# A change to a kernel

A Trainium2 kernel in raw Bass. Each change is traced through the code before it is run; then its result is given, and at the end why.

## The inputs

From the reference program:

~~~python
D_MODEL = 1024
BATCH = 1
SEQ = 256
DEPTH = 1
HEAD_DIM = 64
SWA_HEADS = 8
SWA_KV_HEADS = 2
SWA_GROUP = SWA_HEADS // SWA_KV_HEADS
WINDOW = 128
DIFF_HEADS = 4
DIFF_VDIM = 2 * HEAD_DIM
BLOCK = 128
D_FF = 2816
CONV_WIDTH = 3
RMS_EPS = 1e-6
NEG_INF = -1e30
SWA_Q = SWA_HEADS * HEAD_DIM
SWA_KV = SWA_KV_HEADS * HEAD_DIM
DIFF_QK = DIFF_HEADS * 2 * HEAD_DIM
DIFF_V = DIFF_HEADS * DIFF_VDIM
IN_COLS = SWA_Q + 2 * SWA_KV + 2 * DIFF_QK + DIFF_V + 2 * D_MODEL
MEM_LEN = 256
CONV_CH = 512
CONV_GROUPS = 8
MOBA_HEADS = 8
MOBA_HEAD_DIM = 64
MOBA_WIDTH = MOBA_HEADS * MOBA_HEAD_DIM
MOBA_BLOCK = 256
MOBA_TOPK = 3
MOBA_QCHUNK = 16
MEM_HEADS = 4
MEM_HEAD_DIM = 128
MEM_WIDTH = MEM_HEADS * MEM_HEAD_DIM
N_BRANCH = 3
IN_SPLITS = [CONV_CH, CONV_CH, CONV_CH, MOBA_WIDTH, MOBA_WIDTH, MOBA_WIDTH, MEM_WIDTH,
             D_MODEL, D_MODEL, D_MODEL]
IN_COLS_2 = sum(IN_SPLITS)
FFN_CONV_WIDTH = 3
EPS = 1e-6
_drawn_inputs = setup_inputs
def setup_inputs(seed=0):
    out = dict(first_inputs(seed))
    for name, value in second_inputs(seed + 1).items():
        if name != "x":
            out[name + "_2"] = value
    return out
def setup_inputs(seed=0):
    import zlib
    import numpy as np
    out = dict(_drawn_inputs(seed))
    spreads = {}
    factors = {'norm1_g': 8.0,
     'swa_sinks': 10.855,
     'diff_lambda': 2.778,
     'diff_subln_g': 8.0,
     'norm2_g': 6.901,
     'conv_b': 8.0,
     'g_mix_2': 3.044,
     'b_gate_2': 8.0,
     'conv_b_2': 24.376,
     'moba_q_gain_2': 32.643,
     'moba_k_gain_2': 31.266,
     'g_mem_2': 8.0,
     'memq_gain_2': 8.0,
     'memk_gain_2': 8.0,
     'g_ffn_2': 15.069,
     'ffn_conv_b_2': 21.249}
    for name, (base, spread) in spreads.items():
        noise = np.random.default_rng([zlib.crc32(name.encode()), seed]).standard_normal(out[name].shape)
        drawn = base * np.exp(spread * noise) if base else spread * noise
        out[name] = __import__('jax').numpy.asarray(drawn.astype(out[name].dtype))
    for name, factor in factors.items():
        out[name] = (out[name] * factor).astype(out[name].dtype)
    return out
~~~

## The kernel

This version passes the check below. Parts that the changes do not touch are left out, as marked.

~~~python
from contextlib import ExitStack
import numpy as np
import concourse.bass as bass
from concourse import mybir
ALU = mybir.AluOpType
ACT = mybir.ActivationFunctionType
F32 = mybir.dt.float32
F32R = mybir.dt.float32r
I32 = mybir.dt.int32
AX_X = mybir.AxisListType.X
P = 128
D = 1024
KT = D // P
S = 256
NT = S // P
UNIT = 2048
RAW, SPLIT = 4, 4
AHEAD = SPLIT - 1
F = 2816
FJ = F // 256
HD = 64
EPS = 1e-6
BIG = 3e32
LAM_INIT = 0.8 - 0.6
# ... lines 25 to 32 left out
def build_plan():
    plan = []
    w = 0
    def weights(n):
        nonlocal w
# ... lines 38 to 54 stand in the diff
FFN_HEAD = [("a", 0), ("g", 0), ("a", 1), ("g", 1), ("d", 0), ("a", 2)]
STEPS = 4
# ... lines 57 to 69 left out
ITEM_NO.update({("diff", i): 4 + i for i in range(4)})
ITEM_NO.update({("moba", i): 8 + i for i in range(4)})
# ... lines 72 to 78 stand in the diff
    STAT[_name] = (N_STAT, NT * (_tiles * _heads or 1))
    N_STAT += STAT[_name][1]
BCAST = 256
def unit_banks(w):
    for first, n in ((BR1, 4), (BR2, 6)):
        if first <= w < first + n:
            b = 2 * ((w - first) % 4)
            return (b, b + 1)
# ... lines 87 to 94 stand in the diff
        e = "x1" if WO1 <= w < FFN1 else "x5" if WO2 <= w < FFN2 else "dve" if on_dve else "act"
        counts[e] += 1
        done[w] = (e, counts[e])
        before[w] = {last_in[b] for b in unit_banks(w) if b in last_in}
# ... lines 99 to 108 left out
MADE_IDENT, MADE_EPS, MADE_MATRICES, MADE_DIST, MADE_ALL = 2, 3, 9, 11, 18
def two_blocks(nc, t, out):
    ctx = ExitStack()
    with ctx:
        base = [(nc.sbuf_base + 63) // 64 * 64]
        def place(name, shape, dt, at=None):
            n = int(np.prod(shape[1:])) * 4
            where = base[0] if at is None else at
            if at is None:
                base[0] += (n + 63) // 64 * 64
            return nc.alloc_sbuf_tensor_at(name, shape, dt, offset=where), where
        raw, _ = place("raw", [P, RAW, UNIT], F32)
        whi, _ = place("whi", [P, SPLIT, UNIT], F32R)
        wlo, _ = place("wlo", [P, SPLIT, UNIT], F32R)
        x, _ = place("x", [P, KT, S], F32)
        hhi, _ = place("hhi", [P, KT, S], F32R)
# ... lines 125 to 132 stand in the diff
        pt, pt_at = place("pt", [P, 2, 512], F32)
        dist_i, _ = place("dist_i", [P, 384], I32, at=pt_at)
        lam_in, _ = place("lam_in", [P, 4, HD], F32, at=pt_at + 2048)
        dist_swa, _ = place("dist_swa", [P, 384], F32)
        dist_diff, _ = place("dist_diff", [P, 384], F32)
        causal, _ = place("causal", [P, 384], F32)
        vec, _ = place("vec", [P, NV], F32)
        ident, _ = place("ident", [P, P], F32)
        mean_d, _ = place("mean_d", [P, P], F32)
        mean_128, _ = place("mean_128", [P, P], F32)
        mean_64, _ = place("mean_64", [P, P], F32)
        small, _ = place("small", [P, 256], F32)
        std, _ = place("std", [P, N_STAT], F32)
        rstd, _ = place("rstd", [P, N_STAT], F32)
        _, scratch_at = place("scratch", [P, 24, S], F32)
        ada = [place(f"ada{i}", [P, D], F32, at=a + 8 * S * 4)[0] for i, a in enumerate((y_at, ylo_at))]
        gate, _ = place("gate", [P, 24, S], F32, at=scratch_at)
        tmp, _ = place("tmp", [P, KT, S], F32, at=scratch_at + 16 * S * 4)
        conv_c, _ = place("conv_c", [P, 4, S], F32, at=scratch_at + 12 * S * 4)
        conv_t, _ = place("conv_t", [P, 4, S], F32, at=scratch_at + 8 * S * 4)
        conv_u, _ = place("conv_u", [P, 4, S + 2], F32, at=scratch_at + 19 * S * 4)
        sq_lo, _ = place("sq_lo", [P, KT, S], F32, at=scratch_at)
        sq_mid, _ = place("sq_mid", [P, KT, S], F32, at=scratch_at + 8 * S * 4)
        fa, _ = place("fa", [P, 2, 2, S + 2], F32, at=scratch_at)
        fc, _ = place("fc", [P, 2, 2 * S], F32, at=scratch_at + 5 * 1024)
        fg, _ = place("fg", [P, 2, 2 * S], F32, at=scratch_at + 9 * 1024)
        fp, _ = place("fp", [P, 2, 2 * S], F32, at=scratch_at + 13 * 1024)
        cw, _ = place("cw", [P, 2, 4, 2], F32)
        fhi, _ = place("fhi", [P, 2, 2 * S], F32R, at=y_at)
        flo, _ = place("flo", [P, 2, 2 * S], F32R, at=y_at + 4096)
        ps = ctx.enter_context(nc.psum_tensor("ps", [P, 8, 512], F32))
        def f32(ap):
            return ap.bitcast(F32)
        mg = proj
        QA, KA, QD, KD = 0, (4, 13), 5, 9
        Q2, K2, QM = 0, 4, 8
        mod = small[:, 0:48]
        gs1, gs2 = small[:, 48:56], small[:, 56:64]
        half_bg = small[:, 64:88]
        cs = small[:, 88:96]
        csig = small[:, 96:104]
        sinks = small[:, 104:112]
        nmax, rsum, rinv = small[:, 112:116], small[:, 116:120], small[:, 120:124]
        neglam = small[:, 124:125]
        lam_d, lam_e, lam_s = small[:, 126:128], small[:, 128:130], small[:, 130:131]
        gdiff, gmq, gmemq = small[:, 131:132], small[:, 132:133], small[:, 133:134]
        eps = small[:, 134:135]
        one, eps_root = small[:, 135:136], small[:, 140:141]
        rlam = small[:, 136:138]
        def col(name, i=0, n=1):
            c = COLUMN[name] + i
            return vec[:, c:c + n]
        sems = {}
        def sem(name):
            if name not in sems:
                sems[name] = ctx.enter_context(nc.semaphore(name))
            return sems[name]
# ... lines 190 to 192 left out
        gemm_done = sem("gemm_done")
# ... lines 194 to 201 stand in the diff
            array = t[("w_down", "w_down_2")[f] if kind == "d" else ("w_up", "w_up_2")[f]]
            return array.rearrange("u p n -> p u n")[:, bass.ds(j + (FJ if kind == "g" else 0), 1), :]
        block = ctx.enter_context(nc.Block())
        FF = [FFN1, FFN2]
        @block.sync
        def _(sp):
            def load(r, src, it=0):
                if r >= RAW:
                    sp.wait_ge(raw_done, it * BODY + (r - RAW + 1))
# ... lines 211 to 216 stand in the diff
                    load(r, t["w_ada"][n])
                elif not 0 <= c < 3 * FJ:
# ... lines 219 to 227 left out
            for u in range(4):
                sp.wait_ge(sem("x6_ready"), u + 1)
                sp.dma_start(out[u], x[:, 2 * u:2 * u + 2, :].rearrange("p a b -> p (a b)")).then_inc(sem("stored"), 16)
            sp.wait_ge(sem("stored"), 16 * 4)
# ... lines 232 to 237 left out
                ins.then_inc(sem("const_made"), 1)
                pool.wait_ge(sem("const_made"), n)
# ... lines 240 to 260 left out
            assert n == MADE_ALL
# ... lines 262 to 273 stand in the diff
                if w >= NW:
                    return
                r = RAW_OF[("w", w)]
                act.wait_ge(landed[r % RAW], it * (16 * BODY // RAW) + 16 * (r // RAW + 1))
                if w >= SPLIT:
                    act.wait_ge(gemm_done, it * BODY + (w - SPLIT + 1))
                copy(whi[:, w % SPLIT, :], raw[:, r % RAW, :]).then_inc(hi_ready, 1)
            def square_all(src, dst, ready=None, first=0):
                for i in range(4):
                    if ready is not None:
                        act.wait_ge(ready, first + i + 1)
                    copy(dst[:, 2 * i:2 * i + 2, :], src[:, 2 * i:2 * i + 2, :], ACT.Square).then_inc(sem("sq_ready"), 1)
            def root(name, preload=False):
                if preload:
                    copy(eps_root, eps, ACT.Sqrt)
# ... lines 289 to 301 stand in the diff
                copy(dst, src, func, **kw).then_inc(emptied["act"], 1)
            def pair(bank):
# ... lines 304 to 338 stand in the diff
                act.wait_ge(sem("max_ready"), n + 1)
                for m in range(2):
                    for q, (a, b) in enumerate(item_spans(kind)):
                        src = ps[:, SCORE_BANK + m, a - 1:b - 1] if kind == "mem" else probs[:, m, a:b]
# ... lines 343 to 345 left out
            def empty_pt(item):
                act.wait_ge(sem("pt_done"), ITEM_NO[item] + 1)
                w = 512 if item[0] == "mem" else 384
                copy(pt[:, 0, 0:w], ps[:, PT_BANKS[0], 0:w]).then_inc(sem("pt0_ready"), 1)
# ... lines 350 to 360 left out
            def attention(items, s):
# ... lines 362 to 365 left out
                if s in items:
# ... lines 367 to 372 stand in the diff
                    if kind == "qa":
                        empty(w, proj[:, QA + 2 * k:QA + 2 * k + 2, :], pair(bank), scale=HD ** -0.5)
                    elif kind == "kava":
                        act.wait_ge(gemm_done, w + 1)
# ... lines 377 to 409 left out
            def round_merged(k, half):
                for i in range(2):
                    act.wait_ge(sem("merged"), 4 * k + 2 * half + i + 1)
                    c = 4 * half + 2 * i
                    copy(hhi[:, c:c + 2, :], mg[:, c:c + 2, :], scale=0.5).then_inc(sem("mghi_ready"), 1)
            merge_and_project(BR1, 2, WO1, 0, 1)
# ... lines 416 to 422 stand in the diff
                def pad_a(c, j, b, it=0):
                    act.wait_ge(gemm_done, it * BODY + (w0 + c + 1))
# ... lines 425 to 428 left out
                    copy(fa[:, b, :, 2:S + 2], pair(ps[:, (0, 2)[b], :])).then_inc(sem(f"a_ready{f}"), 1)
                def activate(j, b, it=0):
# ... lines 431 to 433 left out
                    copy(fg[:, b, :], fc[:, b, :], func).then_inc(sem(f"act_done{f}"), 1)
                def round_product(j, b, it=0):
                    act.wait_ge(sem(f"glu_done{f}"), it * STEPS + (j + 1))
                    if j >= 2:
# ... lines 438 to 443 stand in the diff
                    if kind == "d" and j + 1 < FJ or kind == "a" and c == 2:
# ... lines 445 to 449 left out
                with act.Fori(0, FFN_LOOPS) as it:
                    for c, (kind, j) in enumerate(FFN_BODY):
# ... lines 452 to 465 stand in the diff
                    if kind in ("q", "k"):
                        act.wait_ge(gemm_done, w + 1)
                        copy(tmp[:, 2 * k:2 * k + 2, :], pair(bank), ACT.Square).then_inc(sem("qk_sq"), 1)
# ... lines 469 to 471 left out
                    elif kind == "qm":
                        c = 2 * (k - 6)
                        act.wait_ge(gemm_done, w + 1)
                        copy(conv_t[:, c:c + 2, :], pair(bank), ACT.Square).then_inc(sem("qm_sq"), 1)
# ... lines 476 to 499 left out
        def _(dve):
            V = nc.vector
            link_n = 0
            def link(ins):
                nonlocal link_n
                link_n += 1
                ins.then_inc(sem("dve_step"), 1)
                dve.wait_ge(sem("dve_step"), link_n)
            def pair(bank):
                return bank.rearrange("p (a b) -> p a b", a=2)
            def fold_ada(a):
# ... lines 511 to 515 left out
                src = raw[:, r % RAW, :].rearrange("p (a b) -> p a b", a=2)
# ... lines 517 to 524 left out
            def split_low(w, it=0):
                if w >= NW:
                    return
                r = RAW_OF[("w", w)]
                dve.wait_ge(hi_ready, it * BODY + (w + 1))
                if w >= SPLIT:
                    dve.wait_ge(gemm_done, it * BODY + (w - SPLIT + 1))
                V.tensor_tensor(wlo[:, w % SPLIT, :], raw[:, r % RAW, :], f32(whi[:, w % SPLIT, :]),
                                ALU.subtract).then_inc(raw_done, 1)
                r += 1
                while r < len(PLAN) and PLAN[r][0] == "ada":
                    fold_ada(PLAN[r][1])
                    r += 1
            def mods(m):
                dve.wait_ge(sem("mod_done"), m + 1)
                V.tensor_tensor(mod[:, 8 * m:8 * m + 8], ps[:, 7, MOD_COL + 8 * m:MOD_COL + 8 * m + 8],
                                col("b_ada", 8 * m, 8), ALU.add).then_inc(sem("mods_ready"), 1)
# ... lines 542 to 545 left out
            def invert(name):
                c, n = STAT[name]
                dve.wait_ge(sem(f"{name}_std"), 1)
                V.reciprocal(rstd[:, c:c + n], std[:, c:c + n]).then_inc(sem(f"{name}_rstd"), 1)
            def spread(name, i=0):
# ... lines 551 to 557 stand in the diff
                    if c >= 2:
                        e = c - 2
                        dve.wait_ge(sem("hhi_ready"), KT * k + e + 1)
                        if shift is None:
                            ins = V.tensor_tensor(hlo[:, e, :], tmp[:, e, :], f32(hhi[:, e, :]), ALU.subtract)
                        else:
                            ins = V.scalar_tensor_tensor(out=hlo[:, e, :], in0=tmp[:, e, :], scalar=shift[:, e:e + 1],
                                                         in1=f32(hhi[:, e, :]), op0=ALU.add, op1=ALU.subtract)
                        ins.then_inc(sem("hlo_ready"), 1)
            def norm_wide(k, name, src, gcol, shift=None):
                invert(name)
# ... lines 569 to 618 stand in the diff
                if kind == "mem":
                    dve.wait_ge(sem("scores_done"), n + 1)
                else:
# ... lines 622 to 630 left out
                    if n == 0:
                        dve.wait_ge(sem("const_made"), MADE_ALL)
# ... lines 633 to 638 left out
                for q, (a, b) in enumerate(item_spans(kind)):
                    src = ps[:, SCORE_BANK:SCORE_BANK + 2, a - 1:b - 1] if kind == "mem" else probs[:, :, a:b]
# ... lines 641 to 679 left out
            def attention(items, s):
                if s - 1 in items:
                    empty_pt(items[s - 1])
                if s in items:
                    scores(items[s])
# ... lines 685 to 690 stand in the diff
                    mods(MOD_SLOTS[s])
# ... lines 692 to 694 left out
                if s == 15:
                    for i in range(2):
                        r = spread("diff", i)
                        c = slice(QD + 2 * i, QD + 2 * i + 2)
                        V.scalar_tensor_tensor(out=proj[:, c, :], in0=proj[:, c, :], scalar=gdiff, in1=r,
                                               op0=ALU.mult, op1=ALU.mult).then_inc(sem("diff_out"), 1)
# ... lines 701 to 750 left out
            for u in range(4):
# ... lines 752 to 754 left out
                dve.wait_ge(gemm_done, w + 1)
                bank = ps[:, unit_banks(w)[0], :]
                for i in range(2):
                    c = 2 * u + i
                    ins = V.scalar_tensor_tensor(out=x[:, c, :], in0=bank[:, S * i:S * i + S],
                                                 scalar=mod[:, 16 + c:17 + c], in1=x[:, c, :], op0=ALU.mult, op1=ALU.add)
                ins.then_inc(sem("x1_ready"), 1)
# ... lines 762 to 768 stand in the diff
                conv_step = sem(f"conv_step{f}")
                V.memset(fa[:, :, :, 0:2].rearrange("p a b c -> p (a b) c"), 0.0).then_inc(sem("pads_ready"), 1)
                dve.wait_ge(sem("pads_ready"), f + 1)
                def convolve(j, b, it=0):
# ... lines 773 to 778 left out
                    for tap in range(3):
                        for c in range(2):
                            dst = fc[:, b, S * c:S * c + S]
                            src = fa[:, b, c, tap:tap + S]
# ... lines 783 to 792 left out
                def gate_it(c, j, b, it=0):
                    dve.wait_ge(sem(f"act_done{f}"), it * STEPS + (j + 1))
                    dve.wait_ge(gemm_done, it * BODY + (w0 + c + 1))
# ... lines 796 to 798 left out
                    V.tensor_tensor(flo[:, b, :], fp[:, b, :], f32(fhi[:, b, :]), ALU.subtract)\
                        .then_inc(sem(f"flo_ready{f}"), 1)
# ... lines 801 to 806 stand in the diff
                    if kind == "d" and j + 1 < FJ or kind == "a" and c == 2:
# ... lines 808 to 816 left out
                dve.wait_ge(gemm_done, w0 + 3 * FJ)
            ffn(0)
            for u in range(4):
                for i in range(2):
                    c = 2 * u + i
# ... lines 822 to 837 stand in the diff
                    for i in range(4):
                        r = spread("qk", i)
                        c = slice(2 * i, 2 * i + 2)
                        V.scalar_tensor_tensor(out=proj[:, c, :], in0=proj[:, c, :],
                                               scalar=gmq if i < 2 else col("moba_k_gain_2"), in1=r,
                                               op0=ALU.mult, op1=ALU.mult).then_inc(sem("qk_ready"), 1)
# ... lines 844 to 846 left out
                if s == 10:
                    for i in range(2):
                        r = spread("qm", i)
                        c = slice(QM + 2 * i, QM + 2 * i + 2)
                        V.scalar_tensor_tensor(out=proj[:, c, :], in0=proj[:, c, :], scalar=gmemq, in1=r,
                                               op0=ALU.mult, op1=ALU.mult).then_inc(sem("qm_ready"), 1)
# ... lines 853 to 861 left out
                if kind == "cb":
                    h = k - 12
                    dve.wait_ge(emptied["dve"], EVACUATED[w - 2][1])
                    for tap in range(3):
                        for i in range(2):
                            c = 2 * h + i
                            src, wt = conv_u[:, c, tap:tap + S], col("conv_w_2", 4 * tap + c)
# ... lines 869 to 899 left out
        def _(pe):
# ... lines 901 to 907 left out
            def begin(w):
                pe.wait_ge(raw_done, RAW_OF[("w", w)] + 1)
                for v in sorted(BANK_BEFORE.get(w, ())):
                    e, n = EVACUATED[v]
                    pe.wait_ge(emptied[e], n)
            def wt(ring, w, kt, c, n, width):
                return ring[:, w % SPLIT, kt * width + c:kt * width + c + n]
            def channels(w, i, width, ah, al, kts, ready=None, last=False, bank=None, it=0):
                b = unit_banks(w)[i // 2] if bank is None else bank
                for kt in range(kts):
                    if ready is not None:
                        pe.wait_ge(ready[0], ready[1] + kt + 1)
                    ins = three(ps[:, b, S * (i % 2):S * (i % 2) + S], wt(whi, w, kt, P * i, P, width),
                                wt(wlo, w, kt, P * i, P, width), ah[:, kt, :], al[:, kt, :], kt == 0, kt == kts - 1)
                if last:
                    ins.then_inc(gemm_done, 1)
            def positions(w, tt, c, n, out_, last=False):
                for kt in range(KT):
                    ins = three(out_, wt(whi, w, kt, c, n, 256), wt(wlo, w, kt, c, n, 256),
                                hhi[:, kt, P * tt:P * tt + P], hlo[:, kt, P * tt:P * tt + P], kt == 0, kt == KT - 1,
                                weights_move=True)
                if last:
                    ins.then_inc(gemm_done, 1)
            def both_channels(w, ready, bank=None):
                b = unit_banks(w)[0] if bank is None else bank
                for kt in range(KT):
                    pe.wait_ge(ready[0], ready[1] + (kt // ready[2]) + 1)
                    for i in range(2):
                        for n, (w_, a_) in enumerate(((whi, hhi), (whi, hlo), (wlo, hhi))):
                            ins = mm(ps[:, b, S * i:S * i + S], wt(w_, w, kt, P * i, P, 256), a_[:, kt, :],
                                     start=kt == 0 and i == 0 and n == 0, stop=kt == KT - 1 and n == 2,
                                     skip_group_check=True)
                ins.then_inc(gemm_done, 1)
            def statistics(name, src, ready):
                tiles, heads, bank, _ = NORMS[name]
                mean = mean_64[:, 0:P:64] if heads == 2 else (mean_128 if heads else mean_d)[:, 0:1]
                for c in range(tiles):
                    if c % 2 == 0:
                        pe.wait_ge(ready[0], ready[1] + c // 2 + 1)
                    for tt in range(NT):
                        if heads:
                            at = (c * NT + tt) * heads
                            ins = mm(ps[:, bank, at:at + heads], src[:, c, P * tt:P * tt + P], mean, start=True, stop=True)
                        else:
                            ins = mm(ps[:, bank, tt:tt + 1], src[:, c, P * tt:P * tt + P], mean,
                                     start=c == 0 and tt == 0, stop=c == KT - 1, skip_group_check=True)
                ins.then_inc(sem(f"{name}_mean"), 1)
            def broadcast(name):
                tiles, heads, _, bank = NORMS[name]
                at = STAT[name][0]
                pe.wait_ge(sem(f"{name}_rstd"), 1)
                for c in range(tiles if heads else 1):
                    for tt in range(NT):
                        b, to = (bank + c // 2, S * (c % 2)) if heads else (bank, BCAST)
                        rows = P // (heads or 1)
                        for h in range(heads or 1):
                            k = at + (c * NT + tt) * (heads or 1) + h
                            ins = mm(ps[rows * h:rows * h + rows, b, to + P * tt:to + P * tt + P],
                                     rstd[:, k:k + 1].to_broadcast([P, rows]), ident[:, :], start=True, stop=True)
                ins.then_inc(sem(f"{name}_spread"), 1)
            def norm_wide(name, n, src):
                statistics(name, src, (sem("sq_ready"), 4 * n))
                broadcast(name)
            def mod_sums(m):
                pe.wait_ge(raw_done, RAW_OF[("ada", 4 * m + 3)] + 1)
                if m:
                    pe.wait_ge(sem("mods_ready"), m)
                if MOD_PV.get(m):
                    pe.wait_ge(sem("yhi_ready"), MOD_PV[m])
                    pe.wait_ge(sem("ylo_ready"), min(4, MOD_PV[m]))
                for c in range(KT):
                    ins = mm(ps[:, 7, MOD_COL + 8 * m + c:MOD_COL + 8 * m + c + 1], ada[m % 2][:, P * c:P * c + P],
# ... lines 980 to 1002 stand in the diff
                n = ITEM_NO[item]
                if n:
                    pe.wait_ge(sem("exp_done"), n)
                if kind == "diff" and i == 0:
                    pe.wait_ge(emptied["act"], EVACUATED[WIN1 + 6][1])
                if kind == "swa" and i == 0:
                    pe.wait_ge(emptied["act"], EVACUATED[WIN1 + 2][1])
                if kind == "moba" and i == 0:
                    pe.wait_ge(sem("qk_ready"), 4)
                if kind == "mem" and i == 0:
                    pe.wait_ge(sem("qm_ready"), 2)
                    pe.wait_ge(sem("kmem_ready"), 2)
                for m in range(2):
# ... lines 1016 to 1024 left out
                    first = 256 if kind == "mem" else 128
# ... lines 1026 to 1088 left out
            for s in range(17):
# ... lines 1090 to 1095 left out
                def halves(i):
# ... lines 1097 to 1100 left out
                    elif kind == "kava":
                        for tt in range(2):
                            positions(w, tt, P, P, ps[:, b, S + P * tt:S + P * tt + P], last=tt == 1)
                    else:
# ... lines 1105 to 1113 stand in the diff
                    broadcast("diff")
            def branch(w, tile0, waits):
# ... lines 1116 to 1120 left out
            def project_merged(o0, k):
                for u in range(4):
                    begin(o0 + u)
                    if u == 0:
                        both_channels(o0, (sem("mglo_ready"), 4 * k, 2))
# ... lines 1126 to 1131 left out
            for u in range(4):
                branch(BR1 + u, 4 * (u % 2), [(sem("ylo_ready"), 4)] if u == 0 else [(sem("ydlo_ready"), 2)])
            project_merged(WO1, 0)
            norm_wide("two", 2, mg)
            def ffn(f):
                w0 = FF[f]
                def up(c, kind, j, it=0):
                    w = w0 + c
                    pe.wait_ge(raw_done, it * BODY + (RAW_OF[("w", w)] + 1))
                    if j >= 2:
# ... lines 1142 to 1148 stand in the diff
                    for i in range(2):
                        channels(w, i, 256, hhi, hlo, KT, last=i == 1, bank=bank)
                def down(c, j, it=0):
                    w = w0 + c
                    first = j == 0 and isinstance(it, int)
# ... lines 1154 to 1157 left out
                    for i in range(KT):
                        for kt in range(2):
                            ins = three(ps[:, 4 + i // 2, S * (i % 2):S * (i % 2) + S], wt(whi, w, kt, P * i, P, D),
                                        wt(wlo, w, kt, P * i, P, D), fhi[:, j % 2, S * kt:S * kt + S],
                                        flo[:, j % 2, S * kt:S * kt + S], first and i % 2 == 0 and kt == 0,
                                        j == FJ - 1 and kt == 1, skip_group_check=True)
# ... lines 1164 to 1169 stand in the diff
                for c, (kind, j) in enumerate(FFN_HEAD):
# ... lines 1171 to 1173 left out
                        slot_(len(FFN_HEAD) + c, kind, j, it)
# ... lines 1175 to 1182 stand in the diff
                b = unit_banks(w)[0]
# ... lines 1184 to 1188 left out
                if s == 0:
                    begin(w)
# ... lines 1191 to 1197 stand in the diff
                if s == 8:
                    pe.wait_ge(sem("qk_ready"), 4)
                    statistics("qm", conv_t, (sem("qm_sq"), 0))
                if s == 9:
                    broadcast("qm")
            for u in range(6):
                r = u % 3
                branch(BR2 + u, 4 * r, [[(sem("yclo_ready"), 2)], [(sem("ylo_ready"), 8)], [(sem("ylo_ready"), 10)]][r])
# ... lines 1206 to 1253 left out
~~~

## The check

Each version is built for the chip and then run in the instruction-level simulator with its race detector on. The run must end, and the outputs must be finite and agree with the reference within bounds. A version can fail by a data race, a semaphore race, a deadlock, NaN or inf, wrong values, a read of memory that it has not written, or a refusal by the build. The simulator fills memory that was never written with NaN and refuses most reads of bytes that still belong to an earlier tile.

## Change 1, to the kernel above

~~~diff
--- before.py
+++ after.py
@@ -38,17 +38,17 @@
         for _ in range(n):
             plan.append(("w", w))
             w += 1
-    after = {-1: (0, 1), 0: (2, 3), 1: (4,), 2: (5,), 3: (6, 7)}
-    after.update({5 + i: (8 + i,) for i in range(5)})
-    after.update({19 + i: (13 + i,) for i in range(7)})
-    after.update({29 + i: (20 + i,) for i in range(4)})
+    after = {-1: range(6), 0: (6, 7)}
+    after.update({1 + i: (8 + i,) for i in range(5)})
+    after.update({15 + i: (13 + i,) for i in range(7)})
+    after.update({FFN1 + i: (20 + i,) for i in range(4)})
     for i in range(-1, NW):
         if i >= 0:
             weights(1)
         plan.extend(("ada", a) for a in after.get(i, ()))
     raw_of = {e: r for r, e in enumerate(plan)}
     return plan, raw_of
-MEMKV, WIN1, BR1, WO1, FFN1 = 0, 4, 21, 25, 29
+WIN1, BR1, WO1, FFN1, MEMKV = 0, 17, 21, 25, 58
 WIN2, BR2, WO2, FFN2 = 62, 88, 94, 98
 NW = 131
 PLAN, RAW_OF = build_plan()
@@ -72,7 +72,7 @@
 ITEM_NO.update({("mem", i): 12 + i for i in range(2)})
 Y_TILE = {"swa": 0, "moba": 4}
 SCORE_BANK, PT_BANKS, PV_BANK, MOD_COL = 4, (3, 6), 7, 384
-NORMS = {"mem": (KT, 0, 3, 3), "one": (KT, 0, 6, 6), "two": (KT, 0, 3, 3), "final": (KT, 0, 3, 3), "mix": (KT, 0, 1, 1),
+NORMS = {"mem": (KT, 0, 3, 3), "one": (KT, 0, 6, 6), "two": (KT, 0, 3, 3), "final": (KT, 0, 3, 3), "mix": (KT, 0, 6, 6),
          "ffn2": (KT, 0, 3, 3), "memk": (4, 1, 4, 4), "diff": (4, 1, 4, 4), "qk": (8, 2, 4, 4), "qm": (4, 1, 6, 6)}
 STAT, N_STAT = {}, 0
 for _name, (_tiles, _heads, _, _) in NORMS.items():
@@ -87,8 +87,8 @@
     return (w % 3,)
 def build_evacuations():
     counts, done, last_in, before = {"act": 0, "dve": 0, "x1": 0, "x5": 0}, {}, {}, {}
-    for w in [*range(FFN1), *range(WIN2, FFN2)]:
-        if w == WIN2:
+    for w in [*range(FFN1), *range(MEMKV, FFN2)]:
+        if w == MEMKV:
             last_in = {}
         on_dve = (BR1 <= w < FFN1 or BR2 <= w < FFN2
                   or WIN2 <= w < BR2 and IN2[w - WIN2][0] in ("cx", "cb"))
@@ -125,8 +125,9 @@
         hlo, _ = place("hlo", [P, KT, S], F32R)
         proj, _ = place("proj", [P, 14, S], F32)
         vtok, _ = place("vtok", [P, NT, 640], F32)
-        kmem, _ = place("kmem", [P, 4, S], F32)
+        kmem, kmem_at = place("kmem", [P, 4, S], F32)
         vmem, _ = place("vmem", [P, NT, 512], F32)
+        mem, _ = place("mem", [P, KT, S], F32, at=kmem_at)
         yhi, y_at = place("yhi", [P, 12, S], F32R)
         ylo, ylo_at = place("ylo", [P, 12, S], F32R)
         probs, probs_at = place("probs", [P, 2, 514], F32)
@@ -194,8 +195,8 @@
         emptied = {"act": sem("emptied_by_act"), "dve": sem("emptied_by_dve"),
                    "x1": sem("x1_ready"), "x5": sem("x5_ready")}
         def unit_source(w):
-            for name, first in (("w_o_2", WO2), ("branches_2", BR2), ("w_in_2", WIN2), ("w_out", WO1),
-                                ("branches", BR1), ("w_in", WIN1), ("w_mem_kv_2", MEMKV)):
+            for name, first in (("w_o_2", WO2), ("branches_2", BR2), ("w_in_2", WIN2), ("w_mem_kv_2", MEMKV),
+                                ("w_out", WO1), ("branches", BR1), ("w_in", WIN1)):
                 if w >= first:
                     return t[name][w - first]
         def ffn_source(f, kind, j):
@@ -211,6 +212,8 @@
                 dst = raw[:, r % RAW:r % RAW + 1, :] if len(src.shape) == 3 else raw[:, r % RAW, :]
                 sp.dma_start(dst, src).then_inc(landed[r % RAW], 16)
             for r, (kind, n) in enumerate(PLAN):
+                if (kind, n) == ("w", 2):
+                    sp.dma_start(mem[:, :, :].rearrange("p a b -> p (a b)"), t["mem_2"]).then_inc(sem("mem_landed"), 16)
                 f = 1 if n >= FFN2 else 0
                 c = n - FF[f]
                 if kind == "ada":
@@ -262,12 +265,11 @@
         @block.scalar
         def _(act):
             act.dma_start(vec[:, :], t["vectors"]).then_inc(sem("vec_landed"), 16)
-            act.dma_start(proj[:, 0:KT, :].rearrange("p a b -> p (a b)"), t["mem_2"]).then_inc(sem("mem_landed"), 16)
+            act.dma_start(x[:, :, :].rearrange("p a b -> p (a b)"), t["x"]).then_inc(sem("x_landed"), 16)
             act.dma_start(lam_in[:, :, :].rearrange("p a b -> p (a b)"),
                           t["diff_lambda"].rearrange("o a b -> o (a b)").to_broadcast([P, 4 * HD]))\
                 .then_inc(sem("lam_landed"), 16)
             act.dma_start(sinks, t["swa_sinks"].to_broadcast([P, 8])).then_inc(sem("sinks_landed"), 16)
-            act.dma_start(x[:, :, :].rearrange("p a b -> p (a b)"), t["x"]).then_inc(sem("x_landed"), 16)
             def copy(dst, src, func=ACT.Copy, **kw):
                 return nc.scalar.activation(dst, src, func, **kw)
             def round_unit(w, it=0):
@@ -289,13 +291,13 @@
                 (c, n), bank = STAT[name], NORMS[name][2]
                 act.wait_ge(sem(f"{name}_mean"), 1)
                 copy(std[:, c:c + n], ps[:, bank, 0:n], ACT.Sqrt, bias=eps).then_inc(sem(f"{name}_std"), 1)
-            def round_h(k, shift=None):
+            def round_h(k, shift=None, src=tmp):
                 for c in range(KT):
                     act.wait_ge(sem("scaled_ready"), KT * k + c + 1)
                     if shift is None:
-                        ins = copy(hhi[:, c, :], tmp[:, c, :])
+                        ins = copy(hhi[:, c, :], src[:, c, :])
                     else:
-                        ins = copy(hhi[:, c, :], tmp[:, c, :], ACT.Identity, bias=shift[:, c:c + 1])
+                        ins = copy(hhi[:, c, :], src[:, c, :], ACT.Identity, bias=shift[:, c:c + 1])
                     ins.then_inc(sem("hhi_ready"), 1)
             def empty(w, dst, src, func=ACT.Copy, **kw):
                 act.wait_ge(gemm_done, w + 1)
@@ -304,35 +306,16 @@
                 return bank.rearrange("p (a b) -> p a b", a=2)
             act.wait_ge(sem("vec_landed"), 16)
             copy(csig, col("c", n=8), ACT.Sigmoid).then_inc(sem("csig_ready"), 1)
+            act.wait_ge(sem("x_landed"), 16)
+            square_all(x, sq_lo)
+            act.wait_ge(sem("const_made"), MADE_EPS)
+            root("one", preload=True)
             act.wait_ge(sem("lam_dots"), 2)
             copy(lam_e, lam_d, ACT.Exp).then_inc(sem("lam_exp"), 1)
-            act.wait_ge(sem("mem_landed"), 16)
-            square_all(proj, sq_mid)
-            act.wait_ge(sem("const_made"), MADE_EPS)
-            root("mem", preload=True)
             round_unit(0)
+            round_unit(1)
             round_h(0)
-            act.wait_ge(sem("x_landed"), 16)
-            square_all(x, sq_lo)
-            round_unit(1)
-            root("one")
             round_unit(2)
-            for w in range(4):
-                bank = ps[:, unit_banks(w)[0], :]
-                if w == 0:
-                    round_unit(3)
-                if w == 3:
-                    root("memk")
-                    round_unit(4)
-                if w < 2:
-                    act.wait_ge(gemm_done, w + 1)
-                    copy(sq_mid[:, 2 * w:2 * w + 2, :], pair(bank), ACT.Square).then_inc(sem("memk_sq"), 1)
-                    empty(w, kmem[:, 2 * w:2 * w + 2, :], pair(bank))
-                else:
-                    empty(w, vmem[:, :, 256 * (w - 2):256 * (w - 2) + 256], pair(bank))
-            round_h(1)
-            round_unit(5)
-            round_unit(6)
             def exps(item):
                 kind, i = item
                 n = ITEM_NO[item]
@@ -367,6 +350,12 @@
                     exps(items[s])
             for s in range(18):
                 round_unit(WIN1 + s + AHEAD)
+                if s == 2:
+                    act.wait_ge(sem("mem_landed"), 16)
+                    act.wait_ge(sem("hlo_ready"), KT)
+                    square_all(mem, tmp)
+                if s == 3:
+                    root("mem")
                 if s >= 1:
                     w, k = WIN1 + s - 1, s - 1
                     kind, bank = IN1[k], ps[:, unit_banks(w)[0], :]
@@ -416,7 +405,7 @@
             square_all(x, mg, sem("x1_ready"))
             root("two", preload=True)
             act.wait_ge(sem("mods_ready"), 4)
-            round_h(2, shift=mod[:, 24:32])
+            round_h(1, shift=mod[:, 24:32])
             def ffn(f):
                 w0 = FF[f]
                 func = (ACT.Gelu, ACT.Silu)[f]
@@ -438,6 +427,9 @@
                         act.wait_ge(gemm_done, it * BODY + (w0 + 3 * j - 1))
                     copy(fhi[:, b, :], fp[:, b, :]).then_inc(sem(f"fhi_ready{f}"), 1)
                 def slot(c, kind, j, it=0):
+                    if f == 0 and c == 3 * FJ - 1:
+                        act.wait_ge(gemm_done, w0 + 3 * FJ - 2)
+                        round_h(2, src=mg)
                     round_unit(w0 + c + AHEAD, it)
                     if kind == "g":
                         pad_a(c - 1, j, j % 2, it)
@@ -452,14 +444,34 @@
                         slot(len(FFN_HEAD) + c, kind, j, it)
                 for c, (kind, j) in enumerate(FFN_TAIL):
                     slot(3 * FJ - len(FFN_TAIL) + c, kind, j)
+            def memory_keys(i):
+                w = MEMKV + i
+                bank = ps[:, unit_banks(w)[0], :]
+                act.wait_ge(gemm_done, w + 1)
+                copy(sq_lo[:, 2 * i:2 * i + 2, :], pair(bank), ACT.Square).then_inc(sem("memk_sq"), 1)
+                empty(w, kmem[:, 2 * i:2 * i + 2, :], pair(bank))
+            def memory_values(i):
+                w = MEMKV + 2 + i
+                empty(w, vmem[:, :, 256 * i:256 * i + 256], pair(ps[:, unit_banks(w)[0], :]))
             ffn(0)
             square_all(x, mg, sem("x2_ready"))
+            round_unit(MEMKV + 3)
+            memory_keys(0)
+            round_unit(MEMKV + 4)
             root("final", preload=True)
+            memory_keys(1)
+            round_unit(MEMKV + 5)
             square_all(x, mg, sem("x3_ready"))
+            memory_values(0)
+            round_unit(MEMKV + 6)
             root("mix")
+            memory_values(1)
             round_h(3)
             for s in range(27):
-                round_unit(WIN2 + s + AHEAD)
+                if s >= 1:
+                    round_unit(WIN2 + s + AHEAD)
+                if s == 2:
+                    root("memk")
                 if s >= 1:
                     w, k = WIN2 + s - 1, s - 1
                     kind, bank = IN2[k][0], ps[:, unit_banks(w)[0], :]
@@ -551,7 +563,7 @@
                 dve.wait_ge(sem(f"{name}_spread"), 1)
                 _, heads, _, bank = NORMS[name]
                 return pair(ps[:, bank + i, :]) if heads else ps[:, bank, BCAST:BCAST + S]
-            def norm_h(k, scaled, shift=None):
+            def norm_h(k, scaled, shift=None, tmp=tmp):
                 for c in range(KT + 2):
                     if c < KT:
                         scaled(c).then_inc(sem("scaled_ready"), 1)
@@ -569,50 +581,42 @@
                 r = spread(name)
                 norm_h(k, lambda c: V.scalar_tensor_tensor(out=tmp[:, c, :], in0=src[:, c, :], scalar=gcol(c), in1=r,
                                                            op0=ALU.mult, op1=ALU.mult), shift)
+            dve.wait_ge(sem("vec_landed"), 16)
+            dve.wait_ge(sem("csig_ready"), 1)
+            link(V.tensor_tensor(cs, col("c", n=8), csig, ALU.mult))
+            fold_ada(0)
+            fold_ada(1)
+            V.tensor_scalar(gdiff, col("diff_subln_g"), 1.0 - LAM_INIT, None, ALU.mult)
+            V.tensor_scalar(gmq, col("moba_q_gain_2"), HD ** -0.5, None, ALU.mult)
+            V.tensor_scalar(gmemq, col("memq_gain_2"), P ** -0.5, None, ALU.mult)
+            V.tensor_scalar(half_bg, col("b_gate_2", n=24), 0.5, None, ALU.mult)
+            fold_ada(2)
+            invert("one")
             dve.wait_ge(sem("lam_landed"), 16)
             for i in range(2):
                 V.tensor_tensor_reduce(out=lam_in[:, 2 * i, :], in0=lam_in[:, 2 * i, :], in1=lam_in[:, 2 * i + 1, :],
                                        scale=1.0, scalar=0.0, op0=ALU.mult, op1=ALU.add,
                                        accum_out=lam_d[:, i:i + 1]).then_inc(sem("lam_dots"), 1)
-            dve.wait_ge(sem("vec_landed"), 16)
-            dve.wait_ge(sem("csig_ready"), 1)
-            V.tensor_scalar(gdiff, col("diff_subln_g"), 1.0 - LAM_INIT, None, ALU.mult)
-            V.tensor_scalar(gmq, col("moba_q_gain_2"), HD ** -0.5, None, ALU.mult)
-            V.tensor_scalar(gmemq, col("memq_gain_2"), P ** -0.5, None, ALU.mult)
-            V.tensor_scalar(half_bg, col("b_gate_2", n=24), 0.5, None, ALU.mult)
-            link(V.tensor_tensor(cs, col("c", n=8), csig, ALU.mult))
-            fold_ada(0)
             dve.wait_ge(sem("const_made"), MADE_DIST)
             V.tensor_copy(dist_diff[:, :], dist_i[:, :]).then_inc(sem("dist_float"), 1)
-            dve.wait_ge(sem("lam_exp"), 1)
-            link(V.tensor_tensor(lam_s, lam_e[:, 0:1], lam_e[:, 1:2], ALU.subtract))
-            link(V.tensor_scalar(neglam, lam_s, LAM_INIT, -1.0, ALU.add, ALU.mult))
-            norm_wide(0, "mem", proj, lambda c: col("g_mem_2", c))
-            fold_ada(1)
-            split_low(0)
-            split_low(1)
-            invert("one")
-            split_low(2)
+            fold_ada(3)
             r = spread("one")
             for c in range(KT):
                 ins = V.tensor_tensor(tmp[:, c, :], x[:, c, :], r, ALU.mult)
             link(ins)
+            dve.wait_ge(sem("lam_exp"), 1)
+            link(V.tensor_tensor(lam_s, lam_e[:, 0:1], lam_e[:, 1:2], ALU.subtract))
+            link(V.tensor_scalar(neglam, lam_s, LAM_INIT, -1.0, ALU.add, ALU.mult))
+            fold_ada(4)
+            fold_ada(5)
             mods(0)
-            split_low(3)
-            invert("memk")
-            split_low(4)
+            split_low(0)
             mods(1)
             gains(gs1, 1, "norm1_g")
-            norm_h(1, lambda c: V.tensor_scalar(tmp[:, c, :], tmp[:, c, :], gs1[:, c:c + 1], mod[:, c:c + 1],
+            norm_h(0, lambda c: V.tensor_scalar(tmp[:, c, :], tmp[:, c, :], gs1[:, c:c + 1], mod[:, c:c + 1],
                                                 ALU.mult, ALU.add))
-            split_low(5)
-            for i in range(2):
-                r = spread("memk", i)
-                dve.wait_ge(emptied["act"], i + 1)
-                V.scalar_tensor_tensor(out=kmem[:, 2 * i:2 * i + 2, :], in0=kmem[:, 2 * i:2 * i + 2, :],
-                                       scalar=col("memk_gain_2"), in1=r,
-                                       op0=ALU.mult, op1=ALU.mult).then_inc(sem("kmem_ready"), 1)
-            split_low(6)
+            split_low(1)
+            split_low(2)
             def scores(item):
                 kind, i = item
                 n = ITEM_NO[item]
@@ -685,6 +689,8 @@
                     normalise(items[s])
             for s in range(18):
                 split_low(WIN1 + s + AHEAD)
+                if s == 3:
+                    invert("mem")
                 if s - 2 in ITEMS1:
                     low_pv(ITEMS1[s - 2])
                 if s in MOD_SLOTS:
@@ -762,7 +768,7 @@
                 if u == 0:
                     mods(4)
                     gains(gs2, 4, "norm2_g")
-            norm_wide(2, "two", x, lambda c: gs2[:, c:c + 1], shift=mod[:, 24:32])
+            norm_wide(1, "two", x, lambda c: gs2[:, c:c + 1], shift=mod[:, 24:32])
             def ffn(f):
                 w0 = FF[f]
                 table = col(("conv_w", "ffn_conv_w_2")[f], n=88).rearrange("p (a b) -> p a b", b=22)
@@ -801,6 +807,11 @@
                 def slot(c, kind, j, it=0):
                     if f == 0 and c == 3:
                         mods(5)
+                    if f == 0 and c == 3 * FJ - 1:
+                        r = spread("mem")
+                        norm_h(2, lambda c: V.scalar_tensor_tensor(out=mg[:, c, :], in0=mem[:, c, :],
+                                                                   scalar=col("g_mem_2", c), in1=r,
+                                                                   op0=ALU.mult, op1=ALU.mult), tmp=mg)
                     split_low(w0 + c + AHEAD, it)
                     if kind == "g":
                         convolve(j, j % 2, it)
@@ -822,16 +833,29 @@
                     ins = V.scalar_tensor_tensor(out=x[:, c, :], in0=ps[:, 4 + u, S * i:S * i + S],
                                                  scalar=mod[:, 40 + c:41 + c], in1=x[:, c, :], op0=ALU.mult, op1=ALU.add)
                 ins.then_inc(sem("x2_ready"), 1)
+            split_low(MEMKV + 3)
             invert("final")
+            split_low(MEMKV + 4)
             r = spread("final")
             for c in range(KT):
                 ins = V.scalar_tensor_tensor(out=x[:, c, :], in0=x[:, c, :], scalar=col("final_g", c), in1=r,
                                              op0=ALU.mult, op1=ALU.mult)
                 if c % 2:
                     ins.then_inc(sem("x3_ready"), 1)
+            split_low(MEMKV + 5)
+            split_low(MEMKV + 6)
             norm_wide(3, "mix", x, lambda c: col("g_mix_2", c))
             for s in range(27):
-                split_low(WIN2 + s + AHEAD)
+                if s >= 1:
+                    split_low(WIN2 + s + AHEAD)
+                if s == 2:
+                    invert("memk")
+                if s == 3:
+                    for i in range(2):
+                        r = spread("memk", i)
+                        V.scalar_tensor_tensor(out=kmem[:, 2 * i:2 * i + 2, :], in0=kmem[:, 2 * i:2 * i + 2, :],
+                                               scalar=col("memk_gain_2"), in1=r,
+                                               op0=ALU.mult, op1=ALU.mult).then_inc(sem("kmem_ready"), 1)
                 if s == 5:
                     invert("qk")
                 if s == 6:
@@ -980,23 +1004,8 @@
                              one, start=True, stop=True)
                 ins.then_inc(sem("mod_done"), 1)
             pe.wait_ge(sem("const_made"), MADE_MATRICES)
-            norm_wide("mem", 0, sq_mid)
-            for w in range(4):
-                begin(w)
-                if w == 0:
-                    both_channels(w, (sem("hlo_ready"), 0, 1))
-                    statistics("one", sq_lo, (sem("sq_ready"), 4))
-                elif w == 1:
-                    for i in range(2):
-                        channels(w, i, 256, hhi, hlo, KT, last=i == 1)
-                    broadcast("one")
-                else:
-                    for tt in range(2):
-                        positions(w, tt, 0, 256, ps[:, unit_banks(w)[0], 256 * tt:256 * tt + 256], last=tt == 1)
-                if w == 2:
-                    mod_sums(0)
-                    statistics("memk", sq_mid, (sem("memk_sq"), 0))
-            broadcast("memk")
+            norm_wide("one", 0, sq_lo)
+            mod_sums(0)
             mod_sums(1)
             def score_maps(item):
                 kind, i = item
@@ -1105,9 +1114,11 @@
                         channels(w, i, 256, hhi, hlo, KT, last=i == 1)
                 if s == 0:
                     begin(w)
-                    both_channels(w, (sem("hlo_ready"), KT, 1))
+                    both_channels(w, (sem("hlo_ready"), 0, 1))
                     continue
                 slot(w, ITEMS1, s, halves)
+                if s == 2:
+                    statistics("mem", tmp, (sem("sq_ready"), 4))
                 if s == 13:
                     statistics("diff", proj[:, KD:KD + 4, :], (sem("yhi_ready"), 6))
                 if s == 14:
@@ -1142,7 +1153,7 @@
                         pe.wait_ge(sem(f"a_ready{f}" if kind == "a" else f"glu_done{f}"), it * STEPS + (j - 1))
                     bank = 2 * (j % 2) + (kind == "g")
                     if c == 0:
-                        both_channels(w, (sem("hlo_ready"), KT * (2, 4)[f], 1), bank)
+                        both_channels(w, (sem("hlo_ready"), KT * (1, 4)[f], 1), bank)
                         return
                     if c == 3 and f == 0:
                         mod_sums(5)
@@ -1164,6 +1175,9 @@
                     ins.then_inc(gemm_done, 1)
                 def slot_(c, kind, j, it=0):
                     if kind == "d":
+                        if f == 0 and c == 3 * FJ - 2:
+                            pe.wait_ge(sem("glu_done0"), FJ - 1)
+                            broadcast("mem")
                         down(c, j, it)
                     else:
                         up(c, kind, j, it)
@@ -1175,8 +1189,21 @@
                 for c, (kind, j) in enumerate(FFN_TAIL):
                     slot_(3 * FJ - len(FFN_TAIL) + c, kind, j)
             ffn(0)
-            norm_wide("final", 3, mg)
-            norm_wide("mix", 4, mg)
+            begin(MEMKV)
+            both_channels(MEMKV, (sem("hlo_ready"), KT * 2, 1))
+            statistics("final", mg, (sem("sq_ready"), 4 * 3))
+            begin(MEMKV + 1)
+            for i in range(2):
+                channels(MEMKV + 1, i, 256, hhi, hlo, KT, last=i == 1)
+            broadcast("final")
+            for u in range(2):
+                w = MEMKV + 2 + u
+                begin(w)
+                for tt in range(2):
+                    positions(w, tt, 0, 256, ps[:, unit_banks(w)[0], 256 * tt:256 * tt + 256], last=tt == 1)
+                if u == 0:
+                    statistics("mix", mg, (sem("sq_ready"), 4 * 4))
+            broadcast("mix")
             for s in range(26):
                 w = WIN2 + s
                 kind = IN2[s][0]
@@ -1191,7 +1218,12 @@
                     both_channels(w, (sem("hlo_ready"), KT * 3, 1))
                     continue
                 slot(w, ITEMS2, s, halves)
+                if s == 1:
+                    statistics("memk", sq_lo, (sem("memk_sq"), 0))
+                if s == 2:
+                    broadcast("memk")
                 if s == 4:
+                    pe.wait_ge(sem("kmem_ready"), 2)
                     statistics("qk", tmp, (sem("qk_sq"), 0))
                 if s == 5:
                     broadcast("qk")
~~~

### Trace

1. Hunks in order.
 - Plan and constants: six ada units first; MEMKV moves from 0 to 58, WIN1 to 0, FFN1 to 25; WIN2 stays 62.
 - NORMS: "mix" moves from bank 1 to bank 6. build_evacuations: memory units counted after FFN1.
 - `mem` placed over kmem and vmem; unit_source reordered; SP loads `mem_2` before w2.
 - ACT: x loaded first; "one" first; memory rounds removed; `round_h(src=...)`; mem squares at s=2 and root at s=3; mem rounding at FFN slot 32; memory_keys/values after ffn(0); WIN2 rounding guarded by `if s >= 1`.
 - DVE: start-up reordered; mem inverted at s=3, normalised into mg at FFN slot 32; splits MEMKV+3 to +6; the same guard; memk scaled at s=3.
 - PE: "one" alone at the start; mem statistics at s=2, broadcast at c=31; memory units and "final"/"mix" after ffn(0); memk at s=1 and 2.

2. Plan start: entries 0..5 are ada 0..5, w0 is 6, ada 6 and 7 are 7 and 8, w1 is 9, ada 8 is 10, w2 is 11. The DVE folds 0..5 explicitly; `split_low(0)` folds 6 and 7 itself. mods(0) needs ada 3, mods(1) ada 7. Could ACT block on w1? Its load needs raw_done >= 9-4+1 = 6, met by the six folds. ACT reaches `lam_dots` after root("one"), and the DVE produces it after invert("one"). The order is acyclic.

3. `mem` bytes: KT*S*4 = 8192; kmem is 4*256*4 = 4096 and vmem 2*512*4 = 4096, adjacent. Is kmem written while mem is still read? memory_keys(0) waits gemm_done >= 59; unit 58 waits hlo_ready up to 24, which follows the DVE's reads of mem. Squares on ACT precede in the same chain. Closed by `both_channels(MEMKV, (sem("hlo_ready"), KT * 2, 1))`.

4. tmp at s=2: `act.wait_ge(sem("hlo_ready"), KT)` ends the DVE's reads of tmp. PE reads it with sq_ready base 4. The DVE's `invert("mem")` waits mem_std, hence mem_mean, so later DVE writes follow the PE read. Square groups: one 0, mem 4, two 8, final 12, mix 16; the bases agree. Norm numbers 0 one, 1 two, 2 mem, 3 mix agree with `KT * (1, 4)[f]`.

5. Bank 3 with mem statistics at s=2: swa scores wait for WIN1+2's evacuation, and pt transposes follow exps, which ACT issues after root("mem") at s=3. At c=31 the broadcast writes bank 3: `glu_done0 >= 10` covers product j=9, whose g used bank 2*1+1 = 3; g10 uses bank 1. Closed if the unprinted order puts g10 at c=30; FFN_BODY and FFN_TAIL are left out. ACT's `gemm_done >= w0 + 3 * FJ - 2` then covers units through c=30 before hhi is overwritten.

6. Defaults `src=tmp` and `tmp=tmp` take the enclosing tensor at definition. Operands in SBUF/PSUM keep the kind they had. Statistics "memk" writes bank 4 and "mix" bank 6 after the x2 reads that precede the mg squares.

7. Weight rounding, counted out. AHEAD = 3. Start: 0, 1, 2. WIN1 s=0 rounds 3, s=17 rounds 20. FFN slot c rounds w0+c+3: c=0 gives 28, c=32 gives 25+35 = 60. Then `round_unit(MEMKV + 3)` to `+ 6` round 61, 62, 63, 64. The WIN2 loop under `if s >= 1` starts with 62+1+3 = 66. Who rounds 65? At s=0 the expression gives 62+0+3 = 65, and the guard skips it. The DVE has the same calls: 61..64, then 66. Left-out lines are unchanged, and the loop covered 65 at s=0 before, so they supply no 65.

8. Consequence for the counts. After 64, hi_ready has 65 increments. ACT s=1 rounds 66: it waits gemm_done >= 63 and raw entry 90, both reachable; hi_ready = 66. DVE s=1: `dve.wait_ge(hi_ready, it * BODY + (w + 1))` asks 67. Only ACT's round of 67 at s=2 supplies it. Every DVE slot s is now held at its top until ACT enters slot s+1 and rounds.

9. Does ACT always reach slot s+1? At s=1 and 2 it needs PE units 62 and 63 and statistics, which are ready. DVE split 66 then raises raw_done to 90, exactly what `begin(65)` asks, so unit 65 runs with whi/wlo ring slot 1 still holding unit 61: wrong weights, finite. The lag persists.

10. First slot s with an attention item: ACT rounds WIN2+s+3, then runs `exps(items[s])`, whose printed line is `act.wait_ge(sem("max_ready"), n + 1)`. That maximum comes from the DVE's `scores(items[s])` in the same slot, after `split_low(WIN2 + s + AHEAD)`. The split wants one more hi_ready, issued by ACT only at the top of slot s+1. ACT waits for the DVE and the DVE for ACT. The line raising max_ready is not printed, but the DVE's `scores` is its evident place.

11. If that cycle were somehow avoided, the end still fails: rounds number 130 for units 0..130, so `split_low(130)` waits hi_ready >= 131 for ever, and `begin`-type waits on raw_done for the last unit want 155 against 154.

12. Is there a race before the hang? Raw entry 89 (unit 65) lands in raw slot 1 and nobody waits for it; entry 93 goes to the same slot when raw_done >= 90. The Trainium skill's DMA page says two DMAs on one queue are not ordered in their writes, so the queue alone does not order this pair. Entry 89 was issued much earlier, and whether the detector reports two loads of one queue is not shown. It is a real rival.

13. Ranking: the skipped unit 65 is certain on every schedule. It makes a stale weight read and a stall of ACT against DVE. The wrong values never reach a finished output because the run cannot end. The forecast is a hang at the first MoBA or memory item of the second block, with a reported race on the raw ring as the lesser possibility.

Verdict before the run: it deadlocks (chance of passing: 3 in 100).

### Result

The version deadlocked.

~~~text
DeadlockException: Deadlock detected!
simulate(): machine quiescent with 13 timeline(s) still parked — deadlock:
  Core 0: DVE waits for ACT, ACT waits for DVE.
  The program has branches, so an instruction said to be still to come may never run.
  Core 0: DVE is stuck at I-2574 (EventSemaphore, just before kernel.py:544): hi_ready (Sem105) is 76 and must be >= 77. ACT I-1222 (Activation, kernel.py:274) would add 1, but comes 5 instructions after I-1216, where ACT is stuck; 41 more instructions would add to it.
  Core 0: ACT is stuck at I-1216 (Activation, kernel.py:274): max_ready (Sem131) is 8 and must be >= 9. DVE I-2585 (TensorReduce, kernel.py:645) would add 1, but comes 8 instructions after I-2574, where DVE is stuck; 5 more instructions would add to it.
  Core 0: PE is stuck at I-6878 (EventSemaphore, just before kernel.py:1053): probs_ready (Sem181) is 8 and must be >= 9. DVE I-2592 (TensorScalarPtr, kernel.py:664) would add 1, but comes 13 instructions after I-2574, where DVE is stuck; 5 more instructions would add to it.
  Core 0: PL is stuck at I-9333 (EventSemaphore, just after kernel.py:262): barrier_Pool_Activ
~~~

## Trying a fix

Step 7 names the fault and step 10 the cycle. ACT's 76 `hi_ready` increments are units 0 to 64 and 66 to 76; DVE's split of 76, at s=11, asks 77. `max_ready` 9 is MoBA item 0. Both `if s >= 1` guards must admit unit 65.

~~~diff
--- before.py
+++ after.py
@@ -469,6 +469,5 @@
             round_h(3)
             for s in range(27):
-                if s >= 1:
-                    round_unit(WIN2 + s + AHEAD)
+                round_unit(WIN2 + s + AHEAD)
                 if s == 2:
                     root("memk")
@@ -847,6 +846,5 @@
             norm_wide(3, "mix", x, lambda c: col("g_mix_2", c))
             for s in range(27):
-                if s >= 1:
-                    split_low(WIN2 + s + AHEAD)
+                split_low(WIN2 + s + AHEAD)
                 if s == 2:
                     invert("memk")
~~~

Units 0 to 130 are each rounded and split once, so unit number and semaphore count agree again. At s=0, rounding 65 needs `gemm_done` at 62, which `memory_values(1)` already waited for, and raw entry 89 needs only split 61. No new cycle appears. The moved memory work ran without a reported race up to s=11; its values and the later slots are untested, so a hidden second fault is the main risk. Chance of passing: 88 in 100.

The patched version passed the check.

The run confirms that admitting unit 65 on both engines ends the hang, with values within bounds and no race reported; the patched version was not run on a chip. It cures the fault: each unit again has its own rounding and split. The restored calls bring only their own waits, and of the change only the two guards are given up. The two hunks ran together, so neither is proven alone.

## Why change 1 failed

The rule comes from the code: `split_low` waits on `hi_ready` by unit number, `hi_ready` only counts roundings, so both engines have to handle the units without a gap. Before the change the loops ran without a guard, and s=0 supplied unit 65. A chip would hang too, since the semaphore waits themselves form the cycle (not run), and unit 65 would already have been multiplied with unit 61's weights.

The trace in hindsight. The forecast was right. Steps 7, 8 and 10 decided it.

In step 12 the second half of this claim is false: entry 89 "lands in raw slot 1 and nobody waits for it". No wait on `landed` of slot 1 covers it before entry 93 is issued, but unit 69's round waits `landed` on slot 1 for 16*(93//4+1) = 384, which counts entry 89 too. Step 11 is wrong that `raw_done` would reach 154: `split_low(130)` would never pass its wait, so the count would stop at 153. In step 1, ACT loads `x` second, after `vec`, not first.

Step 10 took the unprinted `max_ready` increment from `scores`; the message confirms that it comes from the DVE after the split. Step 5 rested on the unprinted FFN order.

Step 12's race was not reported, though raw_done had reached 99, past the 90 that frees entry 93. In the patched version unit 65 is rounded and split, so step 9's stale weights are gone.

To carry over. When look-ahead calls are moved out of a loop and its first trip is guarded, list the unit numbers on both sides of the guard: a missed one leaves every later wait that counts the missed call's semaphore by unit number one increment short. The run hangs where the engine that raises the semaphore waits, before its next increment, for something that the other engine does only after that wait, or at the latest at the last unit.
